# A change to a kernel

A Trainium2 kernel in Tile. Each change is traced through the code before it is run; then its result is given, and at the end why.

## The inputs

From the reference program:

~~~python
D_MODEL = 1024
BATCH = 1
SEQ = 1024
DEPTH = 2
N_A = DEPTH // 2
N_B = DEPTH - N_A
HEAD_DIM = 64
N_HEADS = D_MODEL // HEAD_DIM
N_META = 16
BLOCK = 128
PAD = BLOCK - N_META
D_DECAY_LORA = max(32, int(round(1.8 * D_MODEL ** 0.5 / 32)) * 32)
D_AAA_LORA = max(32, int(round(1.8 * D_MODEL ** 0.5 / 32)) * 32)
D_MV_LORA = max(32, int(round(1.3 * D_MODEL ** 0.5 / 32)) * 32)
D_GATE_LORA = max(32, int(round(0.6 * D_MODEL ** 0.8 / 32)) * 32)
D_FF = int(math.ceil(8 * D_MODEL / 3 / 256)) * 256
CONV_WIDTH = 3
GN_EPS = 64e-5
RMS_EPS = 1e-6
kernel_name = "yoco_rwkv7_stickbreaking_hybrid"
_drawn_inputs = setup_inputs
def setup_inputs(seed: int = 0) -> dict:
    key = jax.random.key(seed)
    ks = jax.random.split(key, 40)
    counter = iter(range(40))
    def nk():
        return ks[next(counter)]
    def nrm(shape, s):
        return jax.random.normal(nk(), shape, jnp.float32) * s
    def uni(shape, lo, hi):
        return jax.random.uniform(nk(), shape, jnp.float32, lo, hi)
    D, F2 = D_MODEL, 2 * D_FF
    nv = max(N_A - 1, 0)
    return {
        "x": nrm((BATCH, SEQ, D), 1.0),
        "meta_tokens": nrm((N_META, D), 1.0),
        "norm_mix_g": 1.0 + nrm((DEPTH, D), 0.02),
        "norm_ffn_g": 1.0 + nrm((DEPTH, D), 0.02),
        "ffn_up": nrm((DEPTH, D, F2), D ** -0.5),
        "ffn_conv_w": nrm((DEPTH, CONV_WIDTH, F2), CONV_WIDTH ** -0.5),
        "ffn_conv_b": nrm((DEPTH, F2), 0.01),
        "ffn_down": nrm((DEPTH, D_FF, D), D_FF ** -0.5),
        "rw_mix": uni((N_A, 6, D), 0.0, 1.0),
        "rw_wr": nrm((N_A, D, D), D ** -0.5),
        "rw_wk": nrm((N_A, D, D), D ** -0.5),
        "rw_wv": nrm((N_A, D, D), D ** -0.5),
        "rw_wo": nrm((N_A, D, D), D ** -0.5),
        "rw_w0": uni((N_A, D), -6.5, -1.0),
        "rw_w1": nrm((N_A, D, D_DECAY_LORA), D ** -0.5),
        "rw_w2": nrm((N_A, D_DECAY_LORA, D), 0.1 * D_DECAY_LORA ** -0.5),
        "rw_a0": nrm((N_A, D), 0.1),
        "rw_a1": nrm((N_A, D, D_AAA_LORA), D ** -0.5),
        "rw_a2": nrm((N_A, D_AAA_LORA, D), 0.1 * D_AAA_LORA ** -0.5),
        "rw_g1": nrm((N_A, D, D_GATE_LORA), D ** -0.5),
        "rw_g2": nrm((N_A, D_GATE_LORA, D), D_GATE_LORA ** -0.5),
        "rw_kk": 0.85 + nrm((N_A, D), 0.05),
        "rw_ka": 1.0 + nrm((N_A, D), 0.05),
        "rw_rk": nrm((N_A, N_HEADS, HEAD_DIM), 0.1),
        "rw_lnx_g": 1.0 + nrm((N_A, D), 0.02),
        "rw_lnx_b": nrm((N_A, D), 0.01),
        "rw_v0": 1.0 + nrm((nv, D), 0.1),
        "rw_v1": nrm((nv, D, D_MV_LORA), D ** -0.5),
        "rw_v2": nrm((nv, D_MV_LORA, D), 0.1 * D_MV_LORA ** -0.5),
        "kv_norm_g": 1.0 + nrm((D,), 0.02),
        "sb_wk": nrm((D, D), D ** -0.5),
        "sb_wv": nrm((D, D), D ** -0.5),
        "sb_wq": nrm((N_B, D, D), D ** -0.5),
        "sb_wo": nrm((N_B, D, D), D ** -0.5),
        "final_norm_g": 1.0 + nrm((D,), 0.02),
    }
def setup_inputs(seed=0):
    import zlib
    import numpy as np
    out = dict(_drawn_inputs(seed))
    spreads = {}
    factors = {'norm_ffn_g': 3.132,
     'ffn_conv_b': 6.061,
     'rw_w1': 8.0,
     'rw_w2': 8.0,
     'rw_lnx_g': 4.947,
     'rw_lnx_b': 8.0,
     'kv_norm_g': 16.108,
     'final_norm_g': 8.111}
    for name, (base, spread) in spreads.items():
        noise = np.random.default_rng([zlib.crc32(name.encode()), seed]).standard_normal(out[name].shape)
        drawn = base * np.exp(spread * noise) if base else spread * noise
        out[name] = __import__('jax').numpy.asarray(drawn.astype(out[name].dtype))
    for name, factor in factors.items():
        out[name] = (out[name] * factor).astype(out[name].dtype)
    return out
~~~

## The kernel

This version passes the check below. Parts that the changes do not touch are left out, as marked.

~~~python
import math
from contextlib import ExitStack
import concourse.bass as bass
import concourse.tile as tile
from concourse import mybir
from concourse.masks import make_identity
from concourse._compat import with_exitstack
F32 = mybir.dt.float32
F32R = mybir.dt.float32r
AF = mybir.ActivationFunctionType
ALU = mybir.AluOpType
AX = mybir.AxisListType
PSUM = bass.MemoryType.PSUM
DRAM = bass.MemoryType.DRAM
P = 128
D = 1024
KT = 8
NMETA = 16
SEQ = 1024
L = NMETA + SEQ
NP = 8
FF = 2816
NF = FF // P
KAPPA = math.exp(-0.5)
GN_EPS = 64e-5
RMS_EPS = 1e-6
TT = 104
NT = L // TT
SEGS = [(0, 528), (528, 512)]
CHUNKS3 = [(0, 348), (348, 346), (694, 346)]
SEG_OFF = {0: 16, 1: 0}
def halves(n):
    return [(0, n // 2), (n // 2, n // 2)]
@with_exitstack
def kernel_body(ctx: ExitStack, tc: tile.TileContext, a: dict, out: bass.AP, dbg=None, upto=99):
    nc = tc.nc
    mm = nc.tensor.matmul
    V = nc.vector
    S = nc.scalar
    G = nc.gpsimd
    cp = ctx.enter_context(tc.tile_pool(name="cp", bufs=1))
    wp = ctx.enter_context(tc.tile_pool(name="wp", bufs=2))
    mp = ctx.enter_context(tc.tile_pool(name="mp", bufs=1))
    dr = ctx.enter_context(tc.tile_pool(name="dr", bufs=1, space=DRAM))
    pp = ctx.enter_context(tc.tile_pool(name="pp", bufs=1, space=PSUM))
    def ps_d(name):
        return pp.tile([P, 512], F32, tag="d", bufs=3, name=name)
    def ps_a(name):
        return pp.tile([P, 512], F32, tag="a", bufs=2, name=name)
    def ps_c(name):
        return pp.tile([P, 512], F32, tag="c", bufs=2, name=name)
    def ps_y(name):
        return pp.tile([P, 512], F32, tag="y", bufs=1, name=name)
    def mtile(shape, name, dt=F32R):
        return mp.tile(shape, dt, tag="M", bufs=16, name=name)
    def f(ap):
        return ap.bitcast(F32)
    def copy_act(o, i, scale=1.0):
        S.activation(o, i, AF.Copy, scale=scale)
    ident = cp.tile([P, P], F32, name="ident")
    make_identity(nc, ident)
    ones = cp.tile([P, P], F32, name="ones")
    V.memset(ones, 1.0)
    blk = cp.tile([P, P], F32, name="blk")
# ... lines 65 to 67 left out
    sel2 = cp.tile([P, 2], F32, name="sel2")
# ... lines 69 to 71 left out
    blkm = cp.tile([P, P], F32, name="blkm")
# ... lines 73 to 77 left out
    def addp(name, ap2d, n):
        base[name] = sum(r[1] for r in rows)
        rows.append((ap2d, n))
# ... lines 81 to 99 left out
    pcol = cp.tile([P, nrows], F32, name="pcol")
    der = cp.tile([P, 56], F32, name="der")
    def pc(name, i):
        j = base[name] + i
        return pcol[:, j : j + 1]
    def load_params(pool):
        pos = 0
        ntile = (nrows + P - 1) // P
        tiles = []
        for i in range(ntile):
            t = pool.tile([P, P], F32, tag="prow", bufs=2, name=f"prow{i}")
# ... lines 111 to 125 left out
    def wprep(src, kt, m, name, gname=None, gi=0):
        wf = wp.tile([P, kt, m], F32, tag="wf", name=f"wf_{name}")
        nc.sync.dma_start(wf, src)
        if gname is not None:
            b0 = base[gname] + gi
            gb = pcol[:, b0 : b0 + kt].unsqueeze(2).broadcast_to([P, kt, m])
            G.tensor_tensor(wf, wf, gb, op=ALU.mult)
        wh = wp.tile([P, kt, m], F32R, tag="wh", name=f"wh_{name}")
        wl = wp.tile([P, kt, m], F32R, tag="wl", name=f"wl_{name}")
        copy_act(wh, wf)
        G.tensor_tensor(wl, wf, f(wh), op=ALU.subtract)
        return wh, wl
    def wview(w2d, m0, m):
        return w2d.rearrange("(t p) m -> p t m", p=P)[:, :, m0 : m0 + m]
    def dense(ps, W, X, n, c0, kts=None, m0=0, m=P, start=True, stop=True):
        wh, wl = W
        nk = len(X)
        for k in range(nk):
            xh, xl = X[k]
            mm(ps[0:m, 0:n], wh[:, k, m0 : m0 + m], xh[:, c0 : c0 + n], start=start and k == 0, stop=False)
            mm(ps[0:m, 0:n], wh[:, k, m0 : m0 + m], xl[:, c0 : c0 + n], start=False, stop=False)
            mm(ps[0:m, 0:n], wl[:, k, m0 : m0 + m], xh[:, c0 : c0 + n], start=False, stop=stop and k == nk - 1)
    small = ctx.enter_context(tc.tile_pool(name="small", bufs=2))
    def rsqrt_small(x, p, n, scale, eps, mx, name):
        xs = small.tile([P, 16], F32, tag="rx", name=f"rx_{name}")[0:p, 0:n]
# ... lines 151 to 154 left out
        r = small.tile([P, 16], F32, tag="rr", name=f"rr_{name}")[0:p, 0:n]
        t = small.tile([P, 16], F32, tag="rt", name=f"rt_{name}")[0:p, 0:n]
        S.activation(t, xs, AF.Sqrt)
        V.reciprocal(r, t)
        V.tensor_tensor(t, r, r, op=ALU.mult)
        V.tensor_tensor(t, t, xs, op=ALU.mult)
        V.tensor_scalar(t, t, -0.5, 1.5, op0=ALU.mult, op1=ALU.add)
        V.tensor_tensor(r, r, t, op=ALU.mult)
        return r
    def token_rep(rs, dst, name):
        for g0 in range(0, NT, 4):
            gn = min(4, NT - g0)
            ps = ps_a(f"rep_{name}{g0}")
            for i in range(gn):
                dg = small.tile([P, P], F32, tag="dg", name=f"dg_{name}{g0}{i}")
                V.tensor_scalar(dg[0:TT, 0:TT], ident[0:TT, 0:TT], rs[:, g0 + i : g0 + i + 1], None, op0=ALU.mult)
                mm(ps[:, i * TT : (i + 1) * TT], ones[0:TT, :], dg[0:TT, 0:TT], start=True, stop=True)
            copy_act(dst[:, g0 * TT : (g0 + gn) * TT], ps[:, 0 : gn * TT])
    rsrep = None
    xT_s = [dr.tile([P, L], F32, name=f"xT_s{i}") for i in range(KT)]
    hn_s = [dr.tile([P, L], F32, name=f"hn_s{i}") for i in range(KT)]
    r_s = [[dr.tile([P, n], F32, name=f"r_s{i}_{s}") for s, (o, n) in enumerate(SEGS)] for i in range(KT)]
    k_s = [[dr.tile([P, n], F32, name=f"k_s{i}_{s}") for s, (o, n) in enumerate(SEGS)] for i in range(KT)]
    y_s = [dr.tile([P, L], F32, name=f"y_s{i}") for i in range(KT)]
    o_s = [dr.tile([P, L], F32, name=f"o_s{i}") for i in range(KT)]
    with tc.tile_pool(name="p0", bufs=1) as p0:
        load_params(p0)
        x = a["x"][0]
        ss = p0.tile([P, 16], F32, name="ss0")
        xtok = []
        for i in range(NT):
            t = p0.tile([P, D], F32, tag="xtok", bufs=NT, name=f"xtok{i}")
# ... lines 187 to 191 left out
            sq = p0.tile([P, D], F32, tag="sq0", bufs=2, name=f"sq0{i}")
# ... lines 193 to 195 left out
        rep0 = p0.tile([P, L], F32, name="rep0")
        token_rep(rs0, rep0, "n0")
        for kt in range(KT):
            xT = p0.tile([P, L], F32, tag="xT", bufs=3, name=f"xT{kt}")
# ... lines 200 to 208 left out
            hn = p0.tile([P, L], F32, tag="hn", bufs=3, name=f"hn{kt}")
            V.scalar_tensor_tensor(hn, xT, pc("norm_mix_g", kt), rep0, op0=ALU.mult, op1=ALU.mult)
            nc.scalar.dma_start(hn_s[kt], hn)
    def rwkv(rp):
        NS = 528
        scanm = rp.tile([P, NS], F32, name="scanm")
# ... lines 215 to 217 left out
        maskA = rp.tile([P, 2, 64], F32, name="maskA")
        V.memset(maskA, 1.0)
        mask0 = rp.tile([64, 2, 32], F32, name="mask0")
# ... lines 221 to 229 left out
        xinit = rp.tile([P, 8, 32], F32, name="xinit")
# ... lines 231 to 236 left out
        st = [rp.tile([P, 64], F32, tag=f"S{p}", bufs=2, name=f"S0_{p}") for p in range(NP)]
        state = {p: None for p in range(NP)}
        def H(name, dt=F32):
            return rp.tile([P, NS], dt, tag="H", bufs=NH_BUFS, name=name)
        NH_BUFS = 13
        SUB = G
        def mixes(i, s):
            o, n = SEGS[s]
            X = []
            for kt in range(KT):
                hs = rp.tile([P, NS + 1], F32, tag="hs", bufs=2, name=f"hs{s}{i}{kt}")
                if o == 0:
                    V.memset(hs[:, 0:1], 0.0)
                    nc.sync.dma_start(hs[:, 1 : n + 1], hn_s[kt][:, 0:n])
                else:
                    nc.sync.dma_start(hs[:, 0 : n + 1], hn_s[kt][:, o - 1 : o + n])
                t = rp.tile([P, NS], F32, tag="mt", bufs=2, name=f"mt{s}{i}{kt}")[:, 0:n]
                S.activation(t, hs[:, 1 : n + 1], AF.Copy, scale=der[:, i * 8 + kt : i * 8 + kt + 1])
                V.scalar_tensor_tensor(t, hs[:, 0:n], pc("mix", i * 8 + kt), t, op0=ALU.mult, op1=ALU.add)
                xm = mtile([P, 2, NS], f"xm{s}{i}{kt}")
                copy_act(xm[:, 0, 0:n], t)
                G.tensor_tensor(xm[:, 1, 0:n], t, f(xm[:, 0, 0:n]), op=ALU.subtract)
                X.append((xm[:, 0, :], xm[:, 1, :]))
            return X
        def lora_in(s):
            o, n = SEGS[s]
            LW = rp.tile([P, 2, NS], F32R, tag="LW", name=f"LW{s}")
            GH = rp.tile([P, 2, NS], F32R, tag="GH", name=f"GH{s}")
            G3 = rp.tile([96, NS], F32R, tag="G3", name=f"G3{s}")
            for j, (mi, wn, fn) in enumerate(((1, "rw_w1", AF.Tanh), (4, "rw_a1", AF.Copy))):
                X = mixes(mi, s)
                W = wprep(wview(a[wn][0], 0, 64), KT, 64, f"l1{j}{s}")
                t = rp.tile([P, NS], F32, tag="mt", bufs=2, name=f"l1t{j}{s}")
                for c0, cn in halves(n):
                    ps = ps_d(f"l1p{j}{s}{c0}")
                    dense(ps, W, X, cn, c0, m=64)
                    S.activation(t[0:64, c0 : c0 + cn], ps[0:64, 0:cn], fn)
                copy_act(LW[0:64, j, 0:n], t[0:64, 0:n])
                V.tensor_tensor(LW[64:128, j, 0:n], t[0:64, 0:n], f(LW[0:64, j, 0:n]), op=ALU.subtract)
            X = mixes(5, s)
            W = wprep(wview(a["rw_g1"][0], 0, 128), KT, 128, f"g1{s}")
            t = rp.tile([P, NS], F32, tag="mt", bufs=2, name=f"g1t{s}")
            for c0, cn in halves(n):
                ps = ps_d(f"g1p{s}{c0}")
                dense(ps, W, X, cn, c0)
                S.activation(t[:, c0 : c0 + cn], ps[:, 0:cn], AF.Sigmoid)
            copy_act(GH[:, 0, 0:n], t[:, 0:n])
            V.tensor_tensor(GH[:, 1, 0:n], t[:, 0:n], f(GH[:, 0, 0:n]), op=ALU.subtract)
            W = wprep(wview(a["rw_g1"][0], 128, 32), KT, 32, f"g1b{s}")
            t = rp.tile([P, NS], F32, tag="mt", bufs=2, name=f"g1u{s}")
            for c0, cn in halves(n):
                ps = ps_d(f"g1q{s}{c0}")
                dense(ps, W, X, cn, c0, m=32)
                S.activation(t[0:32, c0 : c0 + cn], ps[0:32, 0:cn], AF.Sigmoid)
            copy_act(G3[0:32, 0:n], t[0:32, 0:n])
            copy_act(G3[64:96, 0:n], t[0:32, 0:n])
            V.tensor_tensor(G3[32:64, 0:n], t[0:32, 0:n], f(G3[0:32, 0:n]), op=ALU.subtract)
            return LW, GH, G3
        def proj_spill(mi, wn, dst, s):
            o, n = SEGS[s]
            X = mixes(mi, s)
            for p in range(NP):
                W = wprep(wview(a[wn][0], p * P, P), KT, P, f"{wn}{p}{s}")
                t = rp.tile([P, NS], F32, tag="mt", bufs=2, name=f"{wn}t{p}{s}")
                for c0, cn in halves(n):
                    ps = ps_d(f"{wn}p{p}{s}{c0}")
                    dense(ps, W, X, cn, c0)
                    V.tensor_copy(t[:, c0 : c0 + cn], ps[:, 0:cn])
                nc.sync.dma_start(dst[p][s], t[:, 0:n])
        def head_rs(sq, n, scale, eps, mx, name):
# ... lines 307 to 314 left out
            for h in range(2):
                bc = rp.tile([P, 3, 2, 64], F32, tag="bc", bufs=2, name=f"bc_{name}{h}")
# ... lines 317 to 328 left out
            return res
        def chunks(s):
            if s == 0:
                return [(8, 0, 16, 32)] + [(i, 16 + 64 * i, 64, 64) for i in range(8)]
            return [(i, 64 * i, 64, 64) for i in range(8)]
        def stage_d(p, s, X, lora, ctxd):
            o, n = SEGS[s]
            LW, GH, G3 = lora
            units = []
            def load():
                l2 = wp.tile([P, 4, P], F32, tag="wf", name=f"l2_{p}{s}")
                cs = slice(p * P, (p + 1) * P)
                for h in range(2):
                    nc.sync.dma_start(l2[64 * h : 64 * h + 64, 0, :], a["rw_w2"][0][:, cs])
                    nc.sync.dma_start(l2[64 * h : 64 * h + 64, 1, :], a["rw_a2"][0][:, cs])
                nc.sync.dma_start(l2[:, 2, :], a["rw_g2"][0][0:128, cs])
                for h in range(3):
                    nc.sync.dma_start(l2[32 * h : 32 * h + 32, 3, :], a["rw_g2"][0][128:160, cs])
                l2h = rp.tile([P, 4, P], F32R, tag="l2h", bufs=1, name=f"l2h_{p}{s}")
                l2l = rp.tile([P, 4, P], F32R, tag="l2l", bufs=1, name=f"l2l_{p}{s}")
                copy_act(l2h[:, 0:3, :], l2[:, 0:3, :])
                copy_act(l2h[0:96, 3, :], l2[0:96, 3, :])
                V.tensor_tensor(l2l[:, 0:3, :], l2[:, 0:3, :], f(l2h[:, 0:3, :]), op=ALU.subtract)
                V.tensor_tensor(l2h[64:96, 3, :], l2[64:96, 3, :], f(l2h[64:96, 3, :]), op=ALU.subtract)
                ctxd["l2"] = (l2h, l2l)
                ctxd["s"] = H(f"s{p}{s}")
                ctxd["a"] = H(f"a{p}{s}")
            def lora_wa(j, c0, cn):
                def go():
                    l2h, l2l = ctxd["l2"]
                    ps = ps_d(f"l2p{p}{s}{j}{c0}")
                    mm(ps[:, 0:cn], l2h[:, j, :], LW[:, j, c0 : c0 + cn], start=True, stop=False)
                    mm(ps[:, 0:cn], l2l[0:64, j, :], LW[0:64, j, c0 : c0 + cn], start=False, stop=True)
                    S.activation(
                        ctxd["s" if j == 0 else "a"][:, c0 : c0 + cn], ps[:, 0:cn], AF.Sigmoid,
                        bias=pc("w0" if j == 0 else "a0", p),
                    )
                return go
            def lora_g(c0, cn):
                def go():
                    l2h, l2l = ctxd["l2"]
                    if c0 == 0:
                        ctxd["g"] = H(f"g{p}{s}")
                    ps = ps_d(f"l2g{p}{s}{c0}")
                    mm(ps[:, 0:cn], l2h[:, 2, :], GH[:, 0, c0 : c0 + cn], start=True, stop=False)
                    mm(ps[:, 0:cn], l2h[:, 2, :], GH[:, 1, c0 : c0 + cn], start=False, stop=False)
                    mm(ps[:, 0:cn], l2l[:, 2, :], GH[:, 0, c0 : c0 + cn], start=False, stop=False)
                    mm(ps[:, 0:cn], l2h[0:96, 3, :], G3[:, c0 : c0 + cn], start=False, stop=True)
                    copy_act(ctxd["g"][:, c0 : c0 + cn], ps[:, 0:cn])
                return go
            def vproj(c0, cn):
                def go():
                    if c0 == 0:
                        ctxd["W"] = wprep(wview(a["rw_wv"][0], p * P, P), KT, P, f"wv{p}{s}")
                        ctxd["v"] = H(f"v{p}{s}")
                    ps = ps_d(f"vp{p}{s}{c0}")
                    dense(ps, ctxd["W"], X, cn, c0)
                    copy_act(ctxd["v"][:, c0 : c0 + cn], ps[:, 0:cn])
                return go
            hv = halves(n)
            units.append(load)
            for j in range(2):
                for c0, cn in hv:
                    units.append(lora_wa(j, c0, cn))
            for c0, cn in hv:
                units.append(vproj(c0, cn))
            for c0, cn in hv:
                units.append(lora_g(c0, cn))
            return units
        def stage_e(p, s, cd):
            o, n = SEGS[s]
            chs = chunks(s)
            nm = f"{p}{s}"
            k = H(f"k{nm}")
# ... lines 403 to 414 left out
            sq = H(f"sq{nm}")
# ... lines 416 to 421 left out
            V.tensor_scalar(sq[:, 0:n], av[:, 0:n], pc("ka", p), der[:, 48 + p : 49 + p], op0=ALU.mult, op1=ALU.add)
            G.tensor_tensor(k[:, 0:n], k[:, 0:n], sq[:, 0:n], op=ALU.mult)
            G.tensor_tensor(av[:, 0:n], kk[:, 0:n], av[:, 0:n], op=ALU.mult)
            BK = rp.tile([P, 1024], F32, tag="BK", bufs=1, name=f"BK{nm}")
            AR = mtile([P, 1024], f"AR{nm}", F32)
            sets = [(8, 64, off, BK, AR)]
            if s == 0:
                BK0 = rp.tile([P, 64], F32, tag="BK0", bufs=1, name=f"BK0{nm}")
                AR0 = rp.tile([P, 64], F32, tag="AR0", bufs=2, name=f"AR0{nm}")
# ... lines 431 to 433 left out
            pcs = rp.tile([P, 9], F32, tag="pcs", bufs=2, name=f"pcs{nm}")
            for nch, cl, o0, tb, tr in sets:
                def dv(t, h, nch=nch, cl=cl):
                    return t.rearrange("p (c h t) -> p c h t", c=nch, h=2)[:, :, h, 0:cl]
                def sv3(t, nch=nch, cl=cl, o0=o0):
                    return t[:, o0 : o0 + nch * cl].rearrange("p (c t) -> p c t", t=cl)
# ... lines 440 to 447 left out
                V.tensor_scalar(dv(tr, 0)[:, :, 0:1], sv3(kk)[:, :, 0:1], -1.0, None, op0=ALU.mult)
                ps0 = 0 if cl == 64 else 8
                V.tensor_copy(pcs[:, ps0 : ps0 + nch].unsqueeze(2), sv3(Pd)[:, :, cl - 1 : cl])
            V.scalar_tensor_tensor(r[:, 0:n], r[:, 0:n], pc("rk", p), k[:, 0:n], op0=ALU.mult, op1=ALU.mult)
            bv = H(f"bv{nm}")
            vc = sq
            for c0, cn in halves(n):
# ... lines 455 to 457 left out
                pm = ps_a(f"vm{nm}{c0}")
                mm(pm[:, 0:cn], blkm, v[:, c0 : c0 + cn], start=True, stop=True)
                V.tensor_tensor(vc[:, c0 : c0 + cn], v[:, c0 : c0 + cn], pm[:, 0:cn], op=ALU.subtract)
            Aa = rp.tile([P, 8, 2, 64], F32, tag="Aa", bufs=1, name=f"Aa{nm}")
            Ar = mtile([P, 8, 2, 64], f"Ar{nm}", F32)
            for c4 in range(0, 8, 4):
                for e in range(2):
# ... lines 465 to 475 left out
            if s == 0:
                Aa0 = rp.tile([64, 2, 32], F32, tag="Aa0", bufs=1, name=f"Aa0{nm}")
                Ar0 = rp.tile([64, 2, 32], F32, tag="Ar0", bufs=2, name=f"Ar0{nm}")
                for e in range(2):
                    rsl = slice(64 * e, 64 * e + 64)
                    ps = ps_a(f"A{nm}8{e}")
                    mm(ps[0:64, 0:64], BK0[rsl], AR0[rsl], start=True, stop=True)
                    for h, dst in ((0, Aa0), (1, Ar0)):
                        V.tensor_tensor(dst[:, e, :], ps[0:64, h * 32 : h * 32 + 32], mask0[:, h, :], op=ALU.mult)
            BKt = mtile([P, 8, 2, 64], f"BKt{nm}", F32)
            UV = mtile([P, 8, 2, 64], f"UV{nm}", F32)
            for e in range(2):
                rsl = slice(64 * e, 64 * e + 64)
                ps = ps_a(f"bt{nm}{e}")
                for c in range(8):
# ... lines 491 to 500 left out
            if s == 0:
                BKt0 = rp.tile([64, 2, 64], F32, tag="BKt0", bufs=2, name=f"BKt0{nm}")
                UV0 = rp.tile([64, 2, 64], F32, tag="UV0", bufs=2, name=f"UV0{nm}")
# ... lines 504 to 513 left out
            XT = rp.tile([P, 8, 64], F32, tag="XT", bufs=2, name=f"XT{nm}")
            KV = rp.tile([P, 8, 64], F32, tag="KV", bufs=2, name=f"KV{nm}")
            AD = dr.tile([4, 8, 32, 32], F32, tag="AD", bufs=2, name=f"AD{nm}")
            for q in range(4):
                e, b = q // 2, q % 2
                nc.sync.dma_start(
                    AD[q].rearrange("c j t -> j c t"), Aa[32 * q : 32 * q + 32, 0:8, e, 32 * b : 32 * b + 32]
                )
            AT = rp.tile([P, 32, 32], F32, tag="AT", bufs=1, name=f"AT{nm}")
            for g in range(4):
                nc.sync.dma_start(AT[32 * g : 32 * g + 32], AD.rearrange("q c j t -> (q c) j t"))
            XL = rp.tile([P, 8, 32], F32, tag="XL", bufs=1, name=f"XL{nm}")
            V.tensor_copy(XL, xinit)
            pr = rp.tile([P, 8, 32], F32, tag="prd", bufs=1, name=f"prd{nm}")
            def substitute(eng, X, A, tmp, nl, size):
                for j in range(size - 1):
                    ni = j // 4 + 1
                    w = size - 1 - j
                    shp = [nl, ni, w]
                    eng.tensor_tensor(
                        tmp[0:nl, 0:ni, 0:w], A[0:nl, j : j + 1, j + 1 : size].broadcast_to(shp),
                        X[0:nl, 0:ni, j : j + 1].broadcast_to(shp), op=ALU.mult,
                    )
                    eng.tensor_tensor(
                        X[0:nl, 0:ni, j + 1 : size], X[0:nl, 0:ni, j + 1 : size], tmp[0:nl, 0:ni, 0:w], op=ALU.add
                    )
            substitute(SUB, XL, AT, pr, P, 32)
            XD = dr.tile([4, 8, 32, 32], F32, tag="XD", bufs=2, name=f"XD{nm}")
# ... lines 542 to 544 left out
            X11 = rp.tile([P, 8, 32], F32, tag="x32", bufs=2, name=f"X11{nm}")
            X11t = rp.tile([P, 8, 32], F32, tag="x32", bufs=2, name=f"X11t{nm}")
            for q in range(4):
# ... lines 548 to 550 left out
                if b == 0:
                    nc.sync.dma_start(X11t[sl], XD[q].rearrange("c j t -> j c t"))
                    V.transpose(X11[sl].rearrange("p m t -> p (m t)"), X11t[sl].rearrange("p m t -> p (m t)"))
                else:
                    V.memset(XT[sl, :, 0:32], 0.0)
            ps = ps_a(f"G{nm}")
            for c in range(8):
# ... lines 558 to 563 left out
            GT = rp.tile([P, 8, 32], F32, tag="x32", bufs=2, name=f"GT{nm}")
# ... lines 565 to 575 left out
            for e in range(2):
                sl = slice(64 * e, 64 * e + 32)
                copy_act(XT[sl, :, 32:64], ps[sl, 0:256].rearrange("p (m t) -> p m t", t=32))
            if s == 0:
                XT0 = rp.tile([64, 32], F32, tag="XT0", bufs=2, name=f"XT0{nm}")
                KV0 = rp.tile([64, 64], F32, tag="KV0", bufs=2, name=f"KV0{nm}")
                AD0 = dr.tile([2, 32, 32], F32, tag="AD0", bufs=2, name=f"AD0{nm}")
                for e in range(2):
                    nc.sync.dma_start(AD0[e], Aa0[32 * e : 32 * e + 32, e, :])
                AT0 = rp.tile([8, 32, 32], F32, tag="AT", bufs=1, name=f"AT0{nm}")
                XL0 = rp.tile([8, 8, 32], F32, tag="XL", bufs=1, name=f"XL0{nm}")
                for g in range(4):
                    nc.sync.dma_start(AT0[2 * g : 2 * g + 2], AD0)
                    nc.sync.dma_start(XL0[2 * g : 2 * g + 2], xinit[32 * g : 32 * g + 2])
                pr0 = rp.tile([8, 8, 32], F32, tag="prd", bufs=1, name=f"prd0{nm}")
                substitute(G, XL0, AT0, pr0, 8, 16)
                XD0 = dr.tile([2, 32, 32], F32, tag="XD0", bufs=2, name=f"XD0{nm}")
                xdv = XD0.rearrange("e (i g) t -> g e i t", g=4)
                for g in range(4):
                    nc.sync.dma_start(xdv[g], XL0[2 * g : 2 * g + 2])
                nc.sync.dma_start(XT0, XD0.rearrange("e j t -> (e j) t"))
# ... lines 597 to 605 left out
            if s == 0:
# ... lines 607 to 610 left out
                copy_act(KV0, ps[0:64, 0:64])
            def get(slot):
                if slot == 8:
                    return AR0.rearrange("p (h t) -> p h t", h=2), Ar0, BKt0, UV0, XT0, KV0
                return (
                    AR[:, slot * 128 : slot * 128 + 128].rearrange("p (h t) -> p h t", h=2),
                    Ar[:, slot], BKt[:, slot], UV[:, slot], XT[:, slot], KV[:, slot],
                )
            return dict(get=get, pcs=pcs, bv=bv, g=cd["g"])
        def stage_c(p, s, ed, units):
            o, n = SEGS[s]
            nm = f"{p}{s}"
            y = H(f"y{nm}")
            chs = chunks(s)
            pcs = ed["pcs"]
            for ci, (slot, col, cr, C) in enumerate(chs):
                S0 = state[p]
                arv, Ar, BKt, UV, XT, KV = ed["get"](slot)
                if S0 is not None:
                    R = rp.tile([P, 64], F32, tag="R", bufs=2, name=f"R{nm}{slot}")
                    c1 = ps_c(f"c1{nm}{slot}")
                    for e in range(2):
                        es = slice(64 * e, 64 * e + 64)
                        mm(c1[es, 0:64], arv[es, 0, :], S0[es, :], start=True, stop=True)
                    V.tensor_tensor(R, c1[:, 0:64], KV, op=ALU.add)
                else:
                    R = KV
                c2 = ps_c(f"c2{nm}{slot}")
                for e in range(2):
                    us = slice(C * e, C * e + C)
                    mm(c2[us, 0:64], XT[us, 0:C], R[us, :], start=True, stop=True)
                V.tensor_copy(UV[0:C, 0, :], c2[0:C, 0:64])
                copy_act(UV[C : 2 * C, 1, :], c2[C : 2 * C, 0:64])
                c3 = ps_c(f"c3{nm}{slot}")
                for e in range(2):
                    es = slice(64 * e, 64 * e + 64)
                    mm(c3[es, 0:64], BKt[0 : 2 * C, e, :], UV[0 : 2 * C, e, :], start=True, stop=True)
                S1 = rp.tile([P, 64], F32, tag=f"S{p}", bufs=2, name=f"S{nm}{slot}")
                pcol_ = pcs[:, slot : slot + 1]
                if S0 is not None:
                    Sp = rp.tile([P, 64], F32, tag="Sp", bufs=2, name=f"Sp{nm}{slot}")
                    G.tensor_scalar(Sp, S0, pcol_, None, op0=ALU.mult)
                    V.scalar_tensor_tensor(S1, c3[:, 0:64], pcol_, Sp, op0=ALU.mult, op1=ALU.add)
                else:
                    V.tensor_scalar(S1, c3[:, 0:64], pcol_, None, op0=ALU.mult)
                yp = ps_y(f"yp{nm}{slot}")
                for e in range(2):
                    es = slice(64 * e, 64 * e + 64)
                    mm(
                        yp[es, 0:C], UV[0 : 2 * C, e, :], Ar[0 : 2 * C, e, 0:C], start=True, stop=S0 is None,
                    )
                    if S0 is not None:
                        mm(yp[es, 0:C], S0[es, :], arv[es, 1, :], start=False, stop=True)
                copy_act(y[:, col : col + cr], yp[:, 0:cr])
                state[p] = S1
                nu = (len(units) + len(chs) - 1 - ci) // (len(chs) - ci) if units else 0
                for _ in range(nu):
                    if units:
                        units.pop(0)()
            while units:
                units.pop(0)()
            return y
        def stage_f(p, s, ed, y):
            o, n = SEGS[s]
            nm = f"{p}{s}"
            sq = rp.tile([P, NS], F32, tag="mt", bufs=2, name=f"ysq{nm}")
            S.activation(sq[:, 0:n], y[:, 0:n], AF.Square)
            for pr, c0, cn in head_rs(sq, n, 1.0 / 64, GN_EPS, None, f"gn{nm}"):
                V.scalar_tensor_tensor(
                    y[:, c0 : c0 + cn], y[:, c0 : c0 + cn], pc("lnx_g", p), pr[:, 0:cn], op0=ALU.mult, op1=ALU.mult
                )
            V.scalar_tensor_tensor(
                y[:, 0:n], ed["bv"][:, 0:n], pc("lnx_b", p), y[:, 0:n], op0=ALU.add, op1=ALU.add
            )
            G.tensor_tensor(y[:, 0:n], y[:, 0:n], ed["g"][:, 0:n], op=ALU.mult)
            nc.sync.dma_start(y_s[p][:, o : o + n], y[:, 0:n])
        for s in range(2):
# ... lines 688 to 692 left out
            X = mixes(3, s)
            cds = [dict() for _ in range(NP)]
            eds = [None] * NP
            for p in range(2):
                for u in stage_d(p, s, X, lora, cds[p]):
                    u()
                eds[p] = stage_e(p, s, cds[p])
            for p in range(NP):
                units = stage_d(p + 2, s, X, lora, cds[p + 2]) if p + 2 < NP else []
                y = stage_c(p, s, eds[p], units)
                stage_f(p, s, eds[p], y)
                if p + 2 < NP:
                    eds[p + 2] = stage_e(p + 2, s, cds[p + 2])
    if upto >= 1:
        with tc.tile_pool(name="rp", bufs=1) as rp:
            rwkv(rp)
    def rest(tp):
        def T(name, dt=F32, shape=(P, L)):
            return tp.tile(list(shape), dt, tag="T", bufs=24, name=name)
        def split_load(src, name):
            X = []
            for kt in range(KT):
                t = mtile([P, L], f"{name}f{kt}", F32)
                nc.sync.dma_start(t, src[kt])
                hi = T(f"{name}h{kt}", F32R)
                lo = T(f"{name}l{kt}", F32R)
                copy_act(hi, t)
                V.tensor_tensor(lo, t, f(hi), op=ALU.subtract)
                X.append((hi, lo))
            return X
        def token_stats(h, name):
# ... lines 724 to 735 left out
            rep = cp.tile([P, L], F32, tag="rsrep", bufs=1, name=f"rsrep{name}")
            token_rep(r, rep, name)
            return rep
        def ffn(h, l, up):
            X = []
# ... lines 741 to 751 left out
            def col(j):
                return pcol[:, j : j + 1]
            for f0, fn in groups:
                act = []
                for fi in range(f0, f0 + fn):
# ... lines 757 to 762 left out
                    for c0, cn in CHUNKS3:
                        res = []
                        for j in range(2):
# ... lines 766 to 768 left out
                            u = up.tile([P, 350], F32, tag=f"u{j}", bufs=2, name=f"ut{l}{fi}{j}{c0}")
# ... lines 770 to 775 left out
                            t = up.tile([P, 348], F32, tag=f"t{j}", bufs=1, name=f"tt{l}{fi}{j}{c0}")[:, 0:cn]
# ... lines 777 to 793 left out
                for m2 in range(4):
                    W = wprep(wd[:, f0 : f0 + fn, m2 * 256 : m2 * 256 + 256], fn, 256, f"dn{l}{f0}{m2}")
# ... lines 796 to 803 left out
        Y = split_load(y_s, "y")
# ... lines 805 to 809 left out
        for m in range(KT):
            W = wprep(wview(a["rw_wo"][0], m * P, P), KT, P, f"wo{m}")
# ... lines 812 to 820 left out
        with tc.tile_pool(name="up0", bufs=1) as up:
# ... lines 822 to 833 left out
        with tc.tile_pool(name="up1", bufs=1) as up:
# ... lines 835 to 843 left out
        ps = ps_a("tsF")
# ... lines 845 to 859 left out
    def attention(tp, T, h, token_stats, split_load):
        X = []
# ... lines 862 to 868 left out
        PR = {"k": ("sb_wk", "kv_g", 0), "v": ("sb_wv", "kv_g", 0), "q": ("sb_wq", "norm_mix_g", 8)}
        def dense_units(p, cd):
            units = []
            def unit(nm, c0, cn):
                def go():
                    wn, gname, gi = PR[nm]
                    if c0 == 0:
                        w = a[wn] if nm != "q" else a[wn][0]
                        cd["W"] = wprep(wview(w, p * P, P), KT, P, f"{nm}{p}", gname, gi)
                        cd[nm] = T(f"{nm}f{p}")
                    ps = ps_d(f"{nm}ps{p}{c0}")
                    dense(ps, cd["W"], X, cn, c0)
                    dst = cd[nm] if nm == "q" else cd[nm][:, ::-1]
                    V.tensor_tensor(dst[:, c0 : c0 + cn], ps[:, 0:cn], rep[:, c0 : c0 + cn], op=ALU.mult)
                return go
# ... lines 884 to 887 left out
        def splits(p, cd):
            kf, qf, vf = cd["k"], cd["q"], cd["v"]
            KS = [T(f"KS{e}{p}", F32R) for e in range(2)]
            KL = T(f"KL{p}", F32R)
            QS = [T(f"QS{e}{p}", F32R) for e in range(2)]
# ... lines 893 to 900 left out
            VS = []
# ... lines 902 to 944 left out
        def group(p, e, ib, KS, KL, QS, VS, of):
# ... lines 946 to 997 left out
            tmp = tp.tile([64, 256], F32, tag="avt", bufs=2, name=f"avt{nm}")
# ... lines 999 to 1002 left out
        cds = [dict() for _ in range(NP)]
        for u in dense_units(0, cds[0]):
            u()
        for p in range(NP):
            KS, KL, QS, VS = splits(p, cds[p])
# ... lines 1008 to 1017 left out
        O = split_load_o(T, o_s)
        hn = []
        for m in range(KT):
            t = T(f"hb{m}")
            W = wprep(wview(a["sb_wo"][0], m * P, P), KT, P, f"so{m}")
# ... lines 1023 to 1029 left out
    def split_load_o(T, src):
        X = []
        for kt in range(KT):
            t = T(f"of_{kt}")
            nc.sync.dma_start(t, src[kt])
            hi = T(f"oh{kt}", F32R)
            lo = T(f"ol{kt}", F32R)
            copy_act(hi, t)
            V.tensor_tensor(lo, t, f(hi), op=ALU.subtract)
            X.append((hi, lo))
        return X
    if upto >= 3:
        with tc.tile_pool(name="tp", bufs=1) as tp:
            rest(tp)
    if dbg:
        for nm, lst in (("hn0", hn_s), ("r", r_s), ("k", k_s), ("yo", y_s), ("O", o_s)):
# ... lines 1046 to 1052 left out
_INS = [
# ... lines 1054 to 1058 left out
_OUTS = [((1, SEQ, D), "float32")]
def kernel(**inputs):
# ... lines 1061 to 1067 left out
    for name in _INS:
        arr = _np.ascontiguousarray(inputs[name])
        arrays[f"in_{name}_dram"] = arr
        args[name] = nc.dram_tensor(
# ... lines 1072 to 1074 left out
    for i, (shape, dtype) in enumerate(_OUTS):
        dt = _mybir.dt.from_np(_np.dtype(dtype))
        outs.append(nc.dram_tensor(f"out_{i}_dram", shape, dt, kind="ExternalOutput").ap())
# ... lines 1078 to 1082 left out
~~~

## The check

Each version is built for the chip and then run in the instruction-level simulator with its race detector on. The run must end, and the outputs must be finite and agree with the reference within bounds. A version can fail by a data race, a semaphore race, a deadlock, NaN or inf, wrong values, a read of memory that it has not written, or a refusal by the build. The simulator fills memory that was never written with NaN and refuses most reads of bytes that still belong to an earlier tile. Tile gives a tile its slot at its first write; tiles of one tag take their slots in the order in which the code first writes them, while other ready work may be reordered; a deadlock over slots is found when the kernel is built.

## Change 1, to the kernel above

~~~diff
--- before.py
+++ after.py
@@ -238,8 +238,8 @@
         state = {p: None for p in range(NP)}
         def H(name, dt=F32):
             return rp.tile([P, NS], dt, tag="H", bufs=NH_BUFS, name=name)
-        NH_BUFS = 13
-        SUB = G
+        NH_BUFS = 14
+        SUB = V
         def mixes(i, s):
             o, n = SEGS[s]
             X = []
@@ -335,24 +335,32 @@
             o, n = SEGS[s]
             LW, GH, G3 = lora
             units = []
+            cs = slice(p * P, (p + 1) * P)
             def load():
-                l2 = wp.tile([P, 4, P], F32, tag="wf", name=f"l2_{p}{s}")
-                cs = slice(p * P, (p + 1) * P)
+                l2 = wp.tile([P, 2, P], F32, tag="wf", name=f"l2_{p}{s}")
                 for h in range(2):
                     nc.sync.dma_start(l2[64 * h : 64 * h + 64, 0, :], a["rw_w2"][0][:, cs])
                     nc.sync.dma_start(l2[64 * h : 64 * h + 64, 1, :], a["rw_a2"][0][:, cs])
-                nc.sync.dma_start(l2[:, 2, :], a["rw_g2"][0][0:128, cs])
-                for h in range(3):
-                    nc.sync.dma_start(l2[32 * h : 32 * h + 32, 3, :], a["rw_g2"][0][128:160, cs])
-                l2h = rp.tile([P, 4, P], F32R, tag="l2h", bufs=1, name=f"l2h_{p}{s}")
-                l2l = rp.tile([P, 4, P], F32R, tag="l2l", bufs=1, name=f"l2l_{p}{s}")
-                copy_act(l2h[:, 0:3, :], l2[:, 0:3, :])
-                copy_act(l2h[0:96, 3, :], l2[0:96, 3, :])
-                V.tensor_tensor(l2l[:, 0:3, :], l2[:, 0:3, :], f(l2h[:, 0:3, :]), op=ALU.subtract)
-                V.tensor_tensor(l2h[64:96, 3, :], l2[64:96, 3, :], f(l2h[64:96, 3, :]), op=ALU.subtract)
+                l2h = rp.tile([P, 2, P], F32R, tag="l2h", bufs=2, name=f"l2h_{p}{s}")
+                l2l = rp.tile([P, 2, P], F32R, tag="l2l", bufs=2, name=f"l2l_{p}{s}")
+                copy_act(l2h, l2)
+                V.tensor_tensor(l2l, l2, f(l2h), op=ALU.subtract)
                 ctxd["l2"] = (l2h, l2l)
                 ctxd["s"] = H(f"s{p}{s}")
                 ctxd["a"] = H(f"a{p}{s}")
+            def loadg():
+                l2 = wp.tile([P, 2, P], F32, tag="wf", name=f"lg_{p}{s}")
+                nc.sync.dma_start(l2[:, 0, :], a["rw_g2"][0][0:128, cs])
+                for h in range(3):
+                    nc.sync.dma_start(l2[32 * h : 32 * h + 32, 1, :], a["rw_g2"][0][128:160, cs])
+                l2h = rp.tile([P, 2, P], F32R, tag="l2h", bufs=2, name=f"lgh_{p}{s}")
+                l2l = rp.tile([P, 2, P], F32R, tag="l2l", bufs=2, name=f"lgl_{p}{s}")
+                copy_act(l2h[:, 0, :], l2[:, 0, :])
+                copy_act(l2h[0:96, 1, :], l2[0:96, 1, :])
+                V.tensor_tensor(l2l[:, 0, :], l2[:, 0, :], f(l2h[:, 0, :]), op=ALU.subtract)
+                V.tensor_tensor(l2h[64:96, 1, :], l2[64:96, 1, :], f(l2h[64:96, 1, :]), op=ALU.subtract)
+                ctxd["lg"] = (l2h, l2l)
+                ctxd["g"] = H(f"g{p}{s}")
             def lora_wa(j, c0, cn):
                 def go():
                     l2h, l2l = ctxd["l2"]
@@ -366,14 +374,12 @@
                 return go
             def lora_g(c0, cn):
                 def go():
-                    l2h, l2l = ctxd["l2"]
-                    if c0 == 0:
-                        ctxd["g"] = H(f"g{p}{s}")
+                    l2h, l2l = ctxd["lg"]
                     ps = ps_d(f"l2g{p}{s}{c0}")
-                    mm(ps[:, 0:cn], l2h[:, 2, :], GH[:, 0, c0 : c0 + cn], start=True, stop=False)
-                    mm(ps[:, 0:cn], l2h[:, 2, :], GH[:, 1, c0 : c0 + cn], start=False, stop=False)
-                    mm(ps[:, 0:cn], l2l[:, 2, :], GH[:, 0, c0 : c0 + cn], start=False, stop=False)
-                    mm(ps[:, 0:cn], l2h[0:96, 3, :], G3[:, c0 : c0 + cn], start=False, stop=True)
+                    mm(ps[:, 0:cn], l2h[:, 0, :], GH[:, 0, c0 : c0 + cn], start=True, stop=False)
+                    mm(ps[:, 0:cn], l2h[:, 0, :], GH[:, 1, c0 : c0 + cn], start=False, stop=False)
+                    mm(ps[:, 0:cn], l2l[:, 0, :], GH[:, 0, c0 : c0 + cn], start=False, stop=False)
+                    mm(ps[:, 0:cn], l2h[0:96, 1, :], G3[:, c0 : c0 + cn], start=False, stop=True)
                     copy_act(ctxd["g"][:, c0 : c0 + cn], ps[:, 0:cn])
                 return go
             def vproj(c0, cn):
@@ -392,13 +398,15 @@
                     units.append(lora_wa(j, c0, cn))
             for c0, cn in hv:
                 units.append(vproj(c0, cn))
-            for c0, cn in hv:
-                units.append(lora_g(c0, cn))
-            return units
-        def stage_e(p, s, cd):
+            return units, [loadg] + [lora_g(c0, cn) for c0, cn in hv]
+        def stage_e(p, s, cd, ed):
             o, n = SEGS[s]
-            chs = chunks(s)
             nm = f"{p}{s}"
+            gen = stage_e_gen(p, s, cd, ed, n, nm)
+            def step():
+                next(gen, None)
+            return [step] * 7, [step] * 2
+        def stage_e_gen(p, s, cd, ed, n, nm):
             k = H(f"k{nm}")
             nc.sync.dma_start(k[:, 0:n], k_s[p][s])
             r = H(f"r{nm}")
@@ -412,6 +420,7 @@
             S.activation(Pd[:, 0:n], sv[:, 0:n], AF.Exp, scale=-KAPPA)
             iP = sv
             S.activation(iP[:, 0:n], sv[:, 0:n], AF.Exp, scale=KAPPA)
+            yield
             sq = H(f"sq{nm}")
             S.activation(sq[:, 0:n], k[:, 0:n], AF.Square, scale=pc("kk", p))
             kk = H(f"kk{nm}")
@@ -419,6 +428,7 @@
                 V.scalar_tensor_tensor(
                     kk[:, c0 : c0 + cn], k[:, c0 : c0 + cn], pc("kk", p), pr[:, 0:cn], op0=ALU.mult, op1=ALU.mult
                 )
+            yield
             V.tensor_scalar(sq[:, 0:n], av[:, 0:n], pc("ka", p), der[:, 48 + p : 49 + p], op0=ALU.mult, op1=ALU.add)
             G.tensor_tensor(k[:, 0:n], k[:, 0:n], sq[:, 0:n], op=ALU.mult)
             G.tensor_tensor(av[:, 0:n], kk[:, 0:n], av[:, 0:n], op=ALU.mult)
@@ -448,6 +458,7 @@
                 V.tensor_scalar(dv(tr, 0)[:, :, 0:1], sv3(kk)[:, :, 0:1], -1.0, None, op0=ALU.mult)
                 ps0 = 0 if cl == 64 else 8
                 V.tensor_copy(pcs[:, ps0 : ps0 + nch].unsqueeze(2), sv3(Pd)[:, :, cl - 1 : cl])
+            yield
             V.scalar_tensor_tensor(r[:, 0:n], r[:, 0:n], pc("rk", p), k[:, 0:n], op0=ALU.mult, op1=ALU.mult)
             bv = H(f"bv{nm}")
             vc = sq
@@ -458,6 +469,7 @@
                 pm = ps_a(f"vm{nm}{c0}")
                 mm(pm[:, 0:cn], blkm, v[:, c0 : c0 + cn], start=True, stop=True)
                 V.tensor_tensor(vc[:, c0 : c0 + cn], v[:, c0 : c0 + cn], pm[:, 0:cn], op=ALU.subtract)
+            yield
             Aa = rp.tile([P, 8, 2, 64], F32, tag="Aa", bufs=1, name=f"Aa{nm}")
             Ar = mtile([P, 8, 2, 64], f"Ar{nm}", F32)
             for c4 in range(0, 8, 4):
@@ -482,8 +494,20 @@
                     mm(ps[0:64, 0:64], BK0[rsl], AR0[rsl], start=True, stop=True)
                     for h, dst in ((0, Aa0), (1, Ar0)):
                         V.tensor_tensor(dst[:, e, :], ps[0:64, h * 32 : h * 32 + 32], mask0[:, h, :], op=ALU.mult)
+            XT = rp.tile([P, 8, 64], F32, tag="XT", bufs=2, name=f"XT{nm}")
+            KV = rp.tile([P, 8, 64], F32, tag="KV", bufs=2, name=f"KV{nm}")
+            AD = dr.tile([4, 8, 32, 32], F32, tag="AD", bufs=2, name=f"AD{nm}")
+            for q in range(4):
+                e, b = q // 2, q % 2
+                nc.sync.dma_start(
+                    AD[q].rearrange("c j t -> j c t"), Aa[32 * q : 32 * q + 32, 0:8, e, 32 * b : 32 * b + 32]
+                )
+            AT = rp.tile([P, 32, 32], F32, tag="AT", bufs=1, name=f"AT{nm}")
+            for g in range(4):
+                nc.sync.dma_start(AT[32 * g : 32 * g + 32], AD.rearrange("q c j t -> (q c) j t"))
+            yield
             BKt = mtile([P, 8, 2, 64], f"BKt{nm}", F32)
-            UV = mtile([P, 8, 2, 64], f"UV{nm}", F32)
+            UV = rp.tile([P, 8, 2, 64], F32, tag="UV", bufs=3, name=f"UV{nm}")
             for e in range(2):
                 rsl = slice(64 * e, 64 * e + 64)
                 ps = ps_a(f"bt{nm}{e}")
@@ -511,17 +535,7 @@
                 nc.tensor.transpose(ps[0:16, 0:P], vc[:, 0:16], ident)
                 for e in range(2):
                     copy_act(UV0[32 - 32 * e : 48 - 32 * e, e, :], ps[0:16, e * 64 : e * 64 + 64])
-            XT = rp.tile([P, 8, 64], F32, tag="XT", bufs=2, name=f"XT{nm}")
-            KV = rp.tile([P, 8, 64], F32, tag="KV", bufs=2, name=f"KV{nm}")
-            AD = dr.tile([4, 8, 32, 32], F32, tag="AD", bufs=2, name=f"AD{nm}")
-            for q in range(4):
-                e, b = q // 2, q % 2
-                nc.sync.dma_start(
-                    AD[q].rearrange("c j t -> j c t"), Aa[32 * q : 32 * q + 32, 0:8, e, 32 * b : 32 * b + 32]
-                )
-            AT = rp.tile([P, 32, 32], F32, tag="AT", bufs=1, name=f"AT{nm}")
-            for g in range(4):
-                nc.sync.dma_start(AT[32 * g : 32 * g + 32], AD.rearrange("q c j t -> (q c) j t"))
+            yield
             XL = rp.tile([P, 8, 32], F32, tag="XL", bufs=1, name=f"XL{nm}")
             V.tensor_copy(XL, xinit)
             pr = rp.tile([P, 8, 32], F32, tag="prd", bufs=1, name=f"prd{nm}")
@@ -553,29 +567,6 @@
                     V.transpose(X11[sl].rearrange("p m t -> p (m t)"), X11t[sl].rearrange("p m t -> p (m t)"))
                 else:
                     V.memset(XT[sl, :, 0:32], 0.0)
-            ps = ps_a(f"G{nm}")
-            for c in range(8):
-                for e in range(2):
-                    r0 = 64 * e
-                    mm(
-                        ps[r0 + 32 : r0 + 64, c * 32 : c * 32 + 32], Aa[r0 : r0 + 32, c, e, 32:64], X11[r0 : r0 + 32, c, :],
-                        start=True, stop=True,
-                    )
-            GT = rp.tile([P, 8, 32], F32, tag="x32", bufs=2, name=f"GT{nm}")
-            for e in range(2):
-                sl = slice(64 * e + 32, 64 * e + 64)
-                copy_act(GT[sl].rearrange("p m t -> p (m t)"), ps[sl, 0:256])
-            ps = ps_a(f"G2{nm}")
-            for c in range(8):
-                for e in range(2):
-                    r0 = 64 * e
-                    mm(
-                        ps[r0 : r0 + 32, c * 32 : c * 32 + 32], GT[r0 + 32 : r0 + 64, c, :], XT[r0 + 32 : r0 + 64, c, 32:64],
-                        start=True, stop=True,
-                    )
-            for e in range(2):
-                sl = slice(64 * e, 64 * e + 32)
-                copy_act(XT[sl, :, 32:64], ps[sl, 0:256].rearrange("p (m t) -> p m t", t=32))
             if s == 0:
                 XT0 = rp.tile([64, 32], F32, tag="XT0", bufs=2, name=f"XT0{nm}")
                 KV0 = rp.tile([64, 64], F32, tag="KV0", bufs=2, name=f"KV0{nm}")
@@ -594,6 +585,31 @@
                 for g in range(4):
                     nc.sync.dma_start(xdv[g], XL0[2 * g : 2 * g + 2])
                 nc.sync.dma_start(XT0, XD0.rearrange("e j t -> (e j) t"))
+            yield
+            ps = ps_a(f"G{nm}")
+            for c in range(8):
+                for e in range(2):
+                    r0 = 64 * e
+                    mm(
+                        ps[r0 + 32 : r0 + 64, c * 32 : c * 32 + 32], Aa[r0 : r0 + 32, c, e, 32:64], X11[r0 : r0 + 32, c, :],
+                        start=True, stop=True,
+                    )
+            GT = rp.tile([P, 8, 32], F32, tag="x32", bufs=2, name=f"GT{nm}")
+            for e in range(2):
+                sl = slice(64 * e + 32, 64 * e + 64)
+                copy_act(GT[sl].rearrange("p m t -> p (m t)"), ps[sl, 0:256])
+            ps = ps_a(f"G2{nm}")
+            for c in range(8):
+                for e in range(2):
+                    r0 = 64 * e
+                    mm(
+                        ps[r0 : r0 + 32, c * 32 : c * 32 + 32], GT[r0 + 32 : r0 + 64, c, :], XT[r0 + 32 : r0 + 64, c, 32:64],
+                        start=True, stop=True,
+                    )
+            for e in range(2):
+                sl = slice(64 * e, 64 * e + 32)
+                copy_act(XT[sl, :, 32:64], ps[sl, 0:256].rearrange("p (m t) -> p m t", t=32))
+            yield
             ps = ps_a(f"kv{nm}")
             for c in range(8):
                 for e in range(2):
@@ -616,7 +632,8 @@
                     AR[:, slot * 128 : slot * 128 + 128].rearrange("p (h t) -> p h t", h=2),
                     Ar[:, slot], BKt[:, slot], UV[:, slot], XT[:, slot], KV[:, slot],
                 )
-            return dict(get=get, pcs=pcs, bv=bv, g=cd["g"])
+            ed.update(get=get, pcs=pcs, bv=bv)
+            yield
         def stage_c(p, s, ed, units):
             o, n = SEGS[s]
             nm = f"{p}{s}"
@@ -670,7 +687,7 @@
             while units:
                 units.pop(0)()
             return y
-        def stage_f(p, s, ed, y):
+        def stage_f(p, s, ed, cd, y):
             o, n = SEGS[s]
             nm = f"{p}{s}"
             sq = rp.tile([P, NS], F32, tag="mt", bufs=2, name=f"ysq{nm}")
@@ -682,7 +699,7 @@
             V.scalar_tensor_tensor(
                 y[:, 0:n], ed["bv"][:, 0:n], pc("lnx_b", p), y[:, 0:n], op0=ALU.add, op1=ALU.add
             )
-            G.tensor_tensor(y[:, 0:n], y[:, 0:n], ed["g"][:, 0:n], op=ALU.mult)
+            G.tensor_tensor(y[:, 0:n], y[:, 0:n], cd["g"][:, 0:n], op=ALU.mult)
             nc.sync.dma_start(y_s[p][:, o : o + n], y[:, 0:n])
         for s in range(2):
             lora = lora_in(s)
@@ -692,17 +709,27 @@
                 continue
             X = mixes(3, s)
             cds = [dict() for _ in range(NP)]
-            eds = [None] * NP
-            for p in range(2):
-                for u in stage_d(p, s, X, lora, cds[p]):
+            eds = [dict() for _ in range(NP)]
+            ys = {}
+            Ds = [stage_d(p, s, X, lora, cds[p]) for p in range(NP)]
+            Es = [stage_e(p, s, cds[p], eds[p]) for p in range(NP)]
+            def run(us):
+                for u in us:
                     u()
-                eds[p] = stage_e(p, s, cds[p])
-            for p in range(NP):
-                units = stage_d(p + 2, s, X, lora, cds[p + 2]) if p + 2 < NP else []
-                y = stage_c(p, s, eds[p], units)
-                stage_f(p, s, eds[p], y)
-                if p + 2 < NP:
-                    eds[p + 2] = stage_e(p + 2, s, cds[p + 2])
+            run(Ds[0][0] + Es[0][0] + Ds[1][0] + Es[1][0] + Es[0][1] + Ds[2][0])
+            for t in range(NP):
+                side = []
+                if t >= 1:
+                    side.append(lambda t=t: stage_f(t - 1, s, eds[t - 1], cds[t - 1], ys[t - 1]))
+                if t + 1 < NP:
+                    side += Es[t + 1][1]
+                if t + 2 < NP:
+                    side += Es[t + 2][0]
+                side += Ds[t][1]
+                if t + 3 < NP:
+                    side += Ds[t + 3][0]
+                ys[t] = stage_c(t, s, eds[t], side)
+            stage_f(NP - 1, s, eds[NP - 1], cds[NP - 1], ys[NP - 1])
     if upto >= 1:
         with tc.tile_pool(name="rp", bufs=1) as rp:
             rwkv(rp)
~~~

### Trace

1. The hunks, in order.
- `NH_BUFS` 13 to 14 (tag `H`); `SUB` moves from GpSimd to VectorE.
- `load` is split: `l2`, `l2h`, `l2l` become `[P,2,P]` with bufs=2; the new `loadg` holds the gate weights and allocates `g`.
- `lora_g` reads `ctxd["lg"]` at indices 0 and 1.
- `stage_d` returns two unit lists; `stage_e` becomes a generator run as 7 + 2 steps.
- Yields are added; the `XT`/`KV`/`AD`/`AT` block moves ahead of `BKt`; `UV` leaves tag `M` for its own tag, bufs=3.
- The `G`/`GT`/`G2` block moves behind the `s == 0` block.
- `ed.update` replaces the return; `stage_f` reads `cd["g"]`.
- New order: a prologue, then `stage_c(t)` with a side list.

2. Step count. The yields come after `iP` (1), `kk` (2), `pcs` (3), `vc` (4), the `AT` load (5), the `UV0` copies (6), the `XT0` load (7), `G2` (8) and `ed.update` (9). Nine steps cover all nine parts. Call steps 1 to 7 E1 and steps 8 and 9 E2. `Es[0][1]` runs in the prologue and `Es[t+1][1]` inside `stage_c(t)`, so `ed["pcs"]` exists before `stage_c` reads it. `Ds[t][1]` writes `g(t)` during `stage_c(t)`, before `stage_f(t)` runs in trip t+1.

3. Gate indices. `loadg` writes `l2h[:,0]`, `l2h[0:96,1]` and `l2l[:,0]`, and `lora_g` reads exactly those. `load` writes all 128 partitions of both columns of `l2`, so the whole-tile `copy_act(l2h, l2)` reads written bytes. `SUB = V` works on SBUF tiles that all start at partition 0, which is legal.

4. Space in pool `rp`, per partition. `H` gains 528×4 = 2112 B. `UV` gains 3×8×2×64×4 = 12288 B. `l2h` and `l2l` go from 1×2048 B to 2×1024 B each, no change. Growth is 14400 B. Part of the total can be formed from the printed lines:
- `mp`: 16×4224 = 67584 B.
- `wp`: the `dn` weights depend on `fn`, left out; at least 3×2×4096 = 24576 B.
- `cp`: `rsrep` 4160 B plus constants, about 8 KB; `small` about 1.4 KB.
- `rp` before the change: H 27456, hs 4256, mt 4224, LW 4224, GH 4224, G3 2112, BK 4096, Aa 4096, AT 4096, XT 4096, KV 4096, S 8×512 = 4096, l2h and l2l 4096, bc 3072, scanm 2112, x32 2048, XL, prd, xinit 3072, small tags about 6000; about 87.5 KB.
The sum is about 189 KB before and 204 KB after, against roughly 208 KiB (212992 B) usable according to the Trainium skill's page "SBUF — State Buffer". It fits if `wp` is at the lower bound; if `fn×256×4` exceeds 4096 B, it may not. The total cannot be closed, since `groups` in `ffn` is left out.

5. The prologue order is D(0), E1(0), D(1), E1(1), E2(0), D(2). The question for each tag is whether E1(1) needs a slot that only E2(0) frees.

6. Tag `Aa`, bufs=1. `Aa = rp.tile([P, 8, 2, 64], F32, tag="Aa", bufs=1, ...)` is unchanged and is written in step 5 of E1. Its readers for pair p include the `AD` DMAs (step 5) and `mm(ps[...], Aa[r0 : r0 + 32, c, e, 32:64], X11[...])`, now after the seventh yield, in E2. So `Aa00` stays live until E2(0), while E1(1), written earlier in the code, first writes `Aa10`. That write must wait for the `G00` matmuls. Since ready work may be reordered, this is a deadlock only if a reader of `Aa00`, such as `G00`, depends on something behind `Aa10`.

7. Does it? `G00` writes `ps = ps_a(f"G{nm}")`, tag `a`, bufs=2. Tiles of one tag are first written in code order. E1(1) has tag `a` tiles ahead of it: `vm10…`, `A1080`, `A1081`, `bt100`, `bt101`. `G00` therefore gets its slot after `bt101` and needs one of two slots free. The `A108e` tiles are drained into `Aa0`, bufs=1; whether E2 reads `Aa0` lies in left-out lines. The PSUM tiles that feed the main `Aa` (lines 465 to 475) are left out as well. This path cannot be closed from printed lines, so a tag that can be traced in full is needed.

8. Tag `x32`, bufs=2. Each pair makes `X11`, `X11t` (step 7) and `GT` (step 8). The first writes in code order are:
- `X11t00`, by `nc.sync.dma_start(X11t[sl], ...)`, takes slot A.
- `X11_00`, by `V.transpose(X11[sl]..., X11t[sl]...)`, takes slot B.
- `X11t10` needs a slot. `X11t00` is released after its two transposes (q=0, q=2), so it takes slot A.
- `X11_10` needs a slot. B holds `X11_00` until the `G00` matmuls; A holds `X11t10` until the transposes that write `X11_10`. It must have B, so it waits on `G00`.
- `GT00` comes next in order, after `X11_10`. Once `G00` has run, B goes to `X11_10`, the transposes finish, A frees, and `GT00` takes it.
This resolves only if `G00` can run ahead of the rest of E1(1). In the steady state E2(t+1) precedes E1(t+2), which is the old order.

9. Joining steps 6 to 8. `X11t10` comes from `XD10`, which comes from `substitute(SUB, XL, AT, ...)`, `AT10`, `AD10` and `Aa10`. All of it waits on `G00`, and `G00` waits for its turn in tag `a`. `Aa10` is a masked product of matmuls; the printed `Aa0` form is `V.tensor_tensor(dst, ps, mask)` from a `ps_a` tile, and the loops `for c4 in range(0, 8, 4): for e in range(2)` make four groups. If those four groups use `ps_a` tiles, the first two fill both slots, cannot be drained because `Aa10` has no slot, and the third never gets a bank. `G00` stands behind them and never starts. The cycle is `Aa10` → release of `Aa00` → `G00` → tag `a` order → drain into `Aa10`. The tag of those tiles is unseen. Every printed PSUM tile of `stage_e` uses `ps_a`.

10. Tag `H`, 14 slots, at D(2) in the prologue: of pair 0 and pair 1 mainly `bv` and possibly `v` or `sq` stay; D(2) adds three. In the steady state `y(t-1)`, `y(t)`, `g`, three `bv`, and up to about nine tiles of E1 (k, r, s, a, v, Pd, sq, kk, bv) are near 14; `stage_f(t-1)` runs first and frees three. The count is tight, and the left-out lines prevent an exact figure.

11. Tags `XT` and `pcs`, bufs=2. In trip t=0 the side list holds E1(2), which writes `pcs20` (step 3) and `XT20` (step 7) while pairs 0 and 1 hold both slots. They wait for the end of `stage_c(0)`, which needs tags `c` and `y`, and `H` for `y00`, first written at chunk 0, ahead of E1(2). Later `H` and `a` tiles stall behind it but are not needed by `stage_c(0)`. Tag `M` has X pinning 8 slots, pairs 0 and 1 six more, and pair 2 needs three: `BKt20` waits likewise for `stage_c(0)`. These resolve by reordering.

12. Weighing. The values and indices are consistent, and Tile orders the accesses, so races and wrong values are unlikely. The strongest finding is `Aa` with bufs=1 held into E2(0) while E1(1) precedes it, with `G00` queued in tag `a` behind E1(1)'s tiles. That is a slot cycle found at build, independent of schedule, provided the undrained tiles are of tag `a`. An SBUF shortage from 14400 B of growth is possible but not shown. The forecast is a deadlock reported by the build.

Verdict before the run: it deadlocks (chance of passing: 10 in 100).

### Result

The version deadlocked.

~~~text
DeadlockException: Deadlock detected!
Tile UV020_3394 (needed by I-3401, InstMemset from kernel.py::533) is waiting for a slot of tag 'UV0' of pool 'rp' (bufs=2); all of that tag's slots are held by UV000_2382, UV010_2785.
Tile hs112_7928 (needed by I-7929, InstDMACopy from kernel.py::252) is waiting for a slot of tag 'hs' of pool 'rp' (bufs=2); all of that tag's slots are held by hs110_7912, hs111_7920.
Tile AR030_3948 (needed by I-3950, InstMemset from kernel.py::442) is waiting for a slot of tag 'AR0' of pool 'rp' (bufs=2); all of that tag's slots are held by AR010_2662, AR020_3225.
Tile BK020_3224 (needed by I-3226, InstMemset from kernel.py::441) is waiting for a slot of tag 'BK0' of pool 'rp' (bufs=1); all of that tag's slots are held by BK010_2661.
Tile Aa10_2696 (needed by I-2703, InstTensorTensor from kernel.py::484) is waiting for a slot of tag 'Aa' of pool 'rp' (bufs=1); all of that tag's slots are held by Aa00_2293.
Tile A1040_2712 (needed by I-2713, InstMatmult from kernel.py::481) is waiting for a slot of tag 'a' of pool 'pp' (bufs=2); all of that tag's slots are held by A1000_2698, A1001_2705.
Tile l2p300264_3648 (needed by I-3649, InstMatmult from kernel.py::368) is waiting for a slot of tag 'd' of pool 'pp' (bufs=3); all of that tag's slots are held by l2g000_3575, l2g00264_3604, l2p3000_3644.
Tile l2h_40_4338 (needed by I-4340, InstActivation from kernel.py::59) is waiting for a slot of tag 'l2h' of pool 'rp' (bufs=2); all of that tag's slots are held by l2h_30_3615, lgh_10_4291.
Tile l2_50_5056 (needed by I-5057, InstDMACopy from kernel.py::342) is waiting for a slot of tag 'wf' of pool 'wp' (bufs=2); all of that tag's slots are held by l2_40_4333, lg_20_5009.
Tile XL010_2885 (needed by I-2887, InstDMACopy from kernel.py::580) is waiting for a slot of tag 'XL' of pool 'rp' (bufs=1); all of that tag's slots are held by XL10_2797.
If the tiles on a line above must be live at the same time, raise bufs= for their tag or give some of them another tag.
[cut]
~~~

## Trying a fix

Step 9 found this cycle: Aa10_2696 waits for Aa00_2293, A1000_2698 and A1001_2705 hold both slots of tag 'a', and A1040_2712 waits ahead of G00. The message is cut. E2(0) must precede E1(1), as in later trips; more bufs would cost SBUF.

~~~diff
--- before.py
+++ after.py
@@ -717,5 +717,5 @@
                 for u in us:
                     u()
-            run(Ds[0][0] + Es[0][0] + Ds[1][0] + Es[1][0] + Es[0][1] + Ds[2][0])
+            run(Ds[0][0] + Es[0][0] + Ds[1][0] + Es[0][1] + Es[1][0] + Ds[2][0])
             for t in range(NP):
                 side = []
~~~

The matmuls of G00, and likely the kv00 readers of Aa and Aa0, now take their tag 'a' slots before A1000, so both single-slot tags free without waiting for pair 1. Tag x32 also gets GT00 before X11t10. Later trips already use this order. No bytes are added. The remaining risks are the 14400 B growth, tag H in left-out lines, and BKt20, which waits for stage_c(0) while holding bank slots that stage_c(0) does not need. Chance of passing: 72 in 100.

The patched version passed the check.

The run confirms that the prologue swap clears the deadlock and fits within every limit of the check; it was not run on a chip. The patch cures the fault and gives up only E1(1)'s place ahead of E2(0) in the prologue. "E2(0) must precede E1(1)" is not shown to be the only cure: a second `Aa` slot is untested, and `Aa0`, also bufs=1, might need one too if the left-out `kv00` lines read it. The forecast's `kv00` readers were a guess at left-out lines.

## Why change 1 failed

Tiles of one tag are first written in code order, by the check's rule, so the last reader of a bufs=1 tile must not need a tag that the next pair's drains block. The failing message, as far as it is printed, does not name `G00`; that link comes from the code. Before the change `stage_e` ran whole for one pair, so the `G` block came ahead of the next pair's `Aa`.

On a chip. The build stops while the instructions are being ordered, so no program exists and nothing reaches a chip.

The trace in hindsight. Step 9 decided it, building on steps 6 and 7. It rested on a guess that the four groups in the left-out lines use `ps_a`; the message settles this. Step 4 has a false sum: the items it lists for `rp` add up to about 91.5 KB, not 87.5 KB (its `hs` entry should also be 2×529×4 = 4232 B before padding, not 4256), so the totals are about 193 KB before and 207 KB after, still under about 208 KiB. The doubts on space (step 4, `fn` left out), tag `H` (step 10) and `XT`, `pcs`, `M` (step 11) are settled for the check by the patched version, which differs from the failing one only in the prologue order. The `x32` concern of step 8 depended on the same order and goes with the swap.

To carry over. When a stage is split and parts of different trips are interleaved, check the prologue order separately from the steady state: for each tag whose slots are all held until a reader in the later part has run, see whether that reader needs a slot of another tag, in SBUF or PSUM, whose slots are taken first by tiles that are released only once the next tile of the held tag has its slot.
